# A change to a kernel

A Trainium2 kernel in raw Bass. Each change is traced through the code before it is run; then its result is given, and at the end why.

## The inputs

From the reference program:

~~~python
D_MODEL = 1024
BATCH = 1
SEQ = 512
DEPTH = 2
GRID_W = 64
Q_BLOCK = 128
ROPE_THETA = 10000.0
EPS = 1e-6
GQA_HEADS = 8
GQA_KV_HEADS = 2
GQA_GROUP = GQA_HEADS // GQA_KV_HEADS
GQA_HEAD_DIM = 64
GQA_WIDTH = GQA_HEADS * GQA_HEAD_DIM
GQA_KV_WIDTH = GQA_KV_HEADS * GQA_HEAD_DIM
MLA_HEADS = 8
MLA_Q_RANK = 256
MLA_KV_RANK = 128
MLA_NOPE_DIM = 64
MLA_ROPE_DIM = 32
MLA_V_DIM = 64
MLA_QK_DIM = MLA_NOPE_DIM + MLA_ROPE_DIM
MLA_WIDTH = MLA_HEADS * MLA_V_DIM
MIX_WIDTH = GQA_WIDTH + MLA_WIDTH
IN_SIZES = (GQA_WIDTH, GQA_KV_WIDTH, GQA_KV_WIDTH, MLA_Q_RANK, MLA_KV_RANK + MLA_ROPE_DIM)
IN_WIDTH = sum(IN_SIZES)
IN_OFFSETS = tuple(int(v) for v in np.cumsum(IN_SIZES)[:-1])
MEM_TOKENS = 256
MEM_HEADS = 4
MEM_HEAD_DIM = 128
MEM_WIDTH = MEM_HEADS * MEM_HEAD_DIM
N_EXPERTS = 16
EXPERT_FF = 512
EC_CAPACITY_FACTOR = 2
CHUNK = 64
D_MIX = D_MODEL
A_WIDTH = D_MIX // 4
A_HEADS = 4
A_HEAD_DIM = A_WIDTH // A_HEADS
A_BLOCK = 128
POOL_WINDOWS = (2, 4, 8, 16)
def setup_inputs(seed=0):
    out = dict(first_inputs(seed))
    for name, value in second_inputs(seed + 1).items():
        if name != "x":
            out[name + "_2"] = value
    return out
def setup_inputs(seed=0):
    import zlib
    import numpy as np
    out = dict(_drawn_inputs(seed))
    spreads = {}
    factors = {'ln_mem': 7.04, 'ln_mem_kv': 4.555, 'a_vnorm_g_2': 4.468, 'conv_b_2': 2.714}
    for name, (base, spread) in spreads.items():
        noise = np.random.default_rng([zlib.crc32(name.encode()), seed]).standard_normal(out[name].shape)
        drawn = base * np.exp(spread * noise) if base else spread * noise
        out[name] = __import__('jax').numpy.asarray(drawn.astype(out[name].dtype))
    for name, factor in factors.items():
        out[name] = (out[name] * factor).astype(out[name].dtype)
    return out
~~~

## The kernel

This version passes the check below. Parts that the changes do not touch are left out, as marked.

~~~python
from contextlib import ExitStack
import concourse.bass as bass
from concourse import mybir
F32 = mybir.dt.float32
F32R = mybir.dt.float32r
ALU = mybir.AluOpType
ACT = mybir.ActivationFunctionType
AX = mybir.AxisListType
EPS = 1e-6
KB = 1024
NT = 4
D = 1024
NSTAGE = 6
NW = 3
LAG = 5
V1 = dict(ln_mix=(0, 8), ln_mem=(8, 8), ln_mem_kv=(16, 8), ln_ffn=(24, 8), qn=(32, 1), kn=(33, 1),
          mla_q=(34, 2), mla_kv=(36, 1), on=(37, 8))
NV1 = 45
V2 = dict(norm1=(0, 8), a_vnorm=(8, 2), b_scale=(10, 2), c_norm=(12, 4), norm2=(16, 8),
          conv_w=(24, 132), conv_b=(156, 44))
NV2 = 200
NV = 2 * (NV1 + NV2)
# ... lines 23 to 25 left out
    def __init__(self, eng):
        self.eng, self.used, self.val = eng, False, None
class DTok:
    def __init__(self, sem, val):
        self.sem, self.val = sem, val
class Prog:
    NAMES = ("pe", "act", "dve", "pool", "sp")
    def __init__(self, nc, ctx):
        self.nc, self.ctx = nc, ctx
        self.q = {e: [] for e in self.NAMES}
        self.sems = {e: ctx.enter_context(nc.semaphore(f"s_{e}")) for e in self.NAMES if e != "sp"}
        self.dsems, self.dcount = {}, {}
    def op(self, eng, fn, *waits):
        t = Tok(eng)
        if eng == "pool" and fn is not None:
            waits = waits + tuple(self.last("pool"))
        self.q[eng].append((fn, self.flat(waits), t))
        return t
    def flat(self, waits):
        out = []
        for w in waits:
            if w is None:
                continue
            if isinstance(w, (list, tuple)):
                out += self.flat(w)
            else:
                if isinstance(w, Tok):
                    w.used = True
                out.append(w)
        return out
    def dma(self, eng, sem, fn, *waits):
        if sem not in self.dsems:
            self.dsems[sem] = self.ctx.enter_context(self.nc.semaphore(f"d_{sem}"))
            self.dcount[sem] = 0
        self.dcount[sem] += 16
        t = DTok(sem, self.dcount[sem])
        self.q[eng].append((fn, self.flat(waits), t))
        return t
    def last(self, *engs):
        out = []
        for e in engs:
            for fn, _, t in reversed(self.q[e]):
                if fn is not None and isinstance(t, Tok):
                    out.append(t)
                    break
        return out
# ... lines 72 to 100 left out
    def __init__(self, ap):
        self.ap, self.held, self.free = ap, False, []
def build(nc, x_in, mem_in, wpk, wg, wu, wd, vecs_in, c0_in, rope1_in, rope2_in, dtab_in, pool_in, sgu_in,
          fing_in, out):
    ctx = ExitStack()
    with ctx:
        P = Prog(nc, ctx)
        B0 = 16512
        names = [0]
        def at(name, off, shape, dt=F32):
            names[0] += 1
            return nc.alloc_sbuf_tensor_at(f"{name}_{names[0]}", shape, dt, offset=B0 + off)
        OX, OH, OA, OST, OWH, OWL, OT, OC = (k * KB for k in (0, 16, 48, 136, 160, 172, 184, 196))
        banks = [Bank(ctx.enter_context(nc.psum_tensor(f"ps{i}", [128, 512], F32))) for i in range(8)]
        turn = [0]
        def bank():
            for _ in range(8):
                b = banks[turn[0] % 8]
                turn[0] += 1
                if not b.held:
                    b.held = True
                    return b
            raise RuntimeError("no bank")
        def release(b, *toks):
            b.held, b.free = False, list(toks)
# ... lines 126 to 136 left out
        st = at("st", oc, [128, 256])
# ... lines 138 to 140 left out
        RT = c0[:, C_RT:C_RT + 128]
# ... lines 142 to 144 left out
        mhalf = c0[:, C_MH:C_MH + 16]
        def pe_mm(o, l, r, start, stop, *w, skip=False):
            return P.op("pe", lambda e: e.matmul(o, l, r, start=start, stop=stop, skip_group_check=skip), *w)
        def pe_tr(o, i, *w, n=128):
            return P.op("pe", lambda e: e.transpose(o, i, ident[0:n, 0:n]), *w)
        def act(o, i, f=ACT.Copy, *w, **kw):
            return P.op("act", lambda e: e.activation(o, i, f, **kw), *w)
        def tt(o, a, b, op, *w, eng="dve"):
            return P.op(eng, lambda e: e.tensor_tensor(o, a, b, op), *w)
        def ts(o, a, s1, op0, *w, s2=None, op1=None, eng="dve"):
            if op1 is None:
                return P.op(eng, lambda e: e.tensor_scalar(o, a, s1, None, op0), *w)
            return P.op(eng, lambda e: e.tensor_scalar(o, a, s1, s2, op0, op1), *w)
        def stt(o, a, s, b, op0, op1, *w, eng="dve"):
            return P.op(eng, lambda e: e.scalar_tensor_tensor(out=o, in0=a, scalar=s, in1=b, op0=op0, op1=op1), *w)
        def cp(o, i, *w, eng="dve"):
            return P.op(eng, lambda e: e.tensor_copy(o, i), *w)
        def f(ap):
            return ap.bitcast(F32)
# ... lines 164 to 166 left out
        NCH = wpk.shape[0]
        cs = dict(cur=0, loaded=0, split=0, limit=NCH, wfree=None)
        ch_dma, ch_split, ch_rel = {}, {}, {}
        def ch_load(*w):
            i = cs["loaded"]
            if i >= min(NCH, cs["limit"]):
                return
            cs["loaded"] += 1
            s = stage[i % NSTAGE]
            ch_dma[i] = P.dma("sp", f"st{i % NSTAGE}", lambda e: e.dma_start(s[:, :], wpk[i]),
                              ch_split.get(i - NSTAGE), *w)
# ... lines 178 to 191 left out
        def chunk():
            i = cs["cur"]
            cs["cur"] += 1
            while cs["split"] <= i + 2:
                if not ch_do_split():
                    break
            assert cs["split"] > i
            return i, whi[i % NW], wlo[i % NW], ch_split[i]
        def ch_done(i, tok):
            ch_rel[i] = tok
# ... lines 202 to 215 left out
        def tm(acts, atoks, ntile, emit_out, before={}):
            K = len(acts)
            bs = [bank() for _ in range(ntile)]
            for c in range(K // 2):
# ... lines 220 to 222 left out
                for m in range(ntile):
                    if (c, m) in before:
                        before[c, m]()
                    for kk in range(2):
# ... lines 227 to 229 left out
                        for n, (l, r) in enumerate(((a, h), (a, lo), (al, h))):
                            t = pe_mm(bs[m].ap[:, :], l, r, k == 0 and n == 0, k == K - 1 and n == 2, tk,
                                      bs[m].free if k == 0 else None, atoks[k])
                    if c == K // 2 - 1:
                        emit_out(m, bs[m], t)
                ch_done(i, t)
        def parts(hi, lo, n):
            return [(hi[:, k, :], lo[:, k, :]) for k in range(n)]
        def rsqrt(col, n, *w):
            a = ts(st[:, col:col + n], st[:, col:col + n], EPS, ALU.add, *w, eng="pool")
            return tt(st[:, col:col + n], st[:, col:col + n], mhalf[:, 0:n] if n <= 16 else None, ALU.pow, a, eng="pool")
        xt = [[], [], [], []]
        sst = [[], [], [], []]
        stfree = {}
        def squares(m, h, junk, *w):
            return act(junk, x[:, m, h * 512:(h + 1) * 512], ACT.Square, *w, scale=1.0 / 32.0,
                       accum_out=st[:, 4 * h + m:4 * h + m + 1])
        def row_scale(m):
            o = st[:, 8 + m:9 + m]
            a = ts(o, st[:, m:m + 1], EPS, ALU.add, sst[m], s2=st[:, 4 + m:5 + m], op1=ALU.add, eng="pool")
            return tt(o, o, mhalf[:, 0:1], ALU.pow, a, eng="pool")
        def norm_row(m, free):
            r = row_scale(m)
            return ts(xn[:, m, :], x[:, m, :], st[:, 8 + m:9 + m], ALU.mult, r, xt[m], free)
        def to_features(src, stoks, ntile, gcol, hi, lo, dfree):
            toks = []
            N = ntile * 128
# ... lines 257 to 261 left out
            for k, b in enumerate(bs):
                g = vecs[:, gcol + k:gcol + k + 1]
                a = act(hi[:, k, 0:N], b.ap[:, 0:N], ACT.Copy, b.t, dfree, scale=g)
                d = stt(lo[:, k, 0:N], b.ap[:, 0:N], g, f(hi[:, k, 0:N]), ALU.mult, ALU.subtract, a, b.t, dfree)
                release(b, a, d)
                toks.append([a, d])
            return toks, t
        def two(src, hi, lo, stok, dfree, eng="dve"):
            a = act(hi, src, ACT.Copy, stok, dfree)
            d = tt(lo, src, f(hi), ALU.subtract, a, stok, dfree, eng=eng)
            return [a, d]
        def stat(tiles, toks, rhs, col, n, *w):
            b = bank()
            for m in range(NT):
                for i, s in enumerate(tiles):
                    t = pe_mm(b.ap[:, m * n:(m + 1) * n], s[:, m * 128:(m + 1) * 128], rhs, i == 0,
                              i == len(tiles) - 1, toks[i], b.free)
            return b, t
        def spread(col, n, ind, then):
            def rows():
                rb, fr = rbs.pop(0)
                d = cp(rb[:, :].rearrange("p (a f) -> p a f", a=NT * n),
                       st[:, col:col + NT * n].unsqueeze(2).to_broadcast([128, NT * n, 128 // n]), ind, fr)
                def turned():
                    b = bank()
                    for m in range(NT):
                        t = pe_mm(b.ap[:, m * 128:(m + 1) * 128], rb[:, m * 128:(m + 1) * 128], ident, True, True, d,
                                  b.free if m == 0 else None)
                    rbs.append((rb, t))
                    stfree[col] = t
                    then(b, t)
# ... lines 293 to 295 left out
        def barrier():
            return P.last("pe", "act", "dve", "pool")
        def add_to_x(m, h, b, t):
            o = x[:, m, h * 512:(h + 1) * 512]
            d = tt(o, o, b.ap[:, :], ALU.add, t, xt[m])
            a = squares(m, h, b.ap[:, :], d)
            release(b, a)
            return d, a
        def residual(h, ahead=True):
            def go(m, b, t):
                if h == 0:
                    newx[m], news[m] = [], []
                d, a = add_to_x(m, h, b, t)
                newx[m].append(d)
                news[m].append(a)
                if h == 1:
                    xt[m], sst[m] = newx[m], news[m]
                    if ahead:
                        norm_ahead(m)
            return go
        newx, news = {}, {}
        xnt = {}
        def norm_ahead(m):
            if m == 0:
                xnt["free"] = barrier()
            else:
                xnt[m - 1] = norm_row(m - 1, xnt["free"])
            if m == NT - 1:
                xnt[m] = norm_row(m, xnt["free"])
        later = []
        def tick():
            cur = later[:]
            del later[:]
            for fn in cur:
                fn()
        def flush():
            while later:
                tick()
# ... lines 334 to 337 left out
        for j in range(NSTAGE):
            ch_load()
        rope_d = [P.dma("sp", "rope", lambda e, i=i, t=t: e.dma_start(t[:, :], rope1_in[i]))
                  for i, t in enumerate((cosg, sing, mcs))]
        for m in range(NT):
            sst[m] = [squares(m, h, xn[:, m, h * 512:(h + 1) * 512], xt[m]) for h in range(2)]
            xnt[m] = None
        for e in ("pe", "act", "dve", "pool"):
            P.op(e, None, cd)
        for m in range(NT):
            xnt[m] = norm_row(m, sst[m])
        for _ in range(2):
            ch_do_split()
        def attention(pairs, nk, Pr, PT, done, ptfree):
            KT = nk // 128
            U = [(p, h, qt) for p in range(len(pairs)) for h in range(len(pairs[p])) for qt in range(NT)]
            per = len(pairs[0]) * NT
            s1, s2 = {}, {}
            prfree, sfree = {}, {}
            nP, nPT = len(Pr), len(PT)
            def S(u):
                p, h, qt = U[u]
                terms, v, tok, vtok, scale = pairs[p][h]
                b = bank()
                for n, (q, k) in enumerate(terms):
                    t = pe_mm(b.ap[:, 0:nk], q[:, qt * 128:(qt + 1) * 128], k, n == 0, n == len(terms) - 1, tok, b.free)
                c = 64 + 4 * (u % 8)
                mx = P.op("dve", lambda e: e.tensor_reduce(st[:, c:c + 1], b.ap[:, 0:nk], AX.X, ALU.max), t,
                          sfree.get(u - 8))
                ng = ts(st[:, c + 1:c + 2], st[:, c:c + 1], -scale, ALU.mult, mx)
                pr = Pr[u % nP]
                ex = act(pr, b.ap[:, 0:nk], ACT.Exp, ng, t, prfree.get(u - nP), bias=st[:, c + 1:c + 2], scale=scale,
                         accum_out=st[:, c + 2:c + 3])
                release(b, ex, mx)
                s1[u] = ex
            def N(u):
                c = 64 + 4 * (u % 8)
                pr = Pr[u % nP]
                rc = P.op("dve", lambda e: e.reciprocal(st[:, c + 3:c + 4], st[:, c + 2:c + 3]), s1[u])
                nm = ts(pr, pr, st[:, c + 3:c + 4], ALU.mult, rc, s1[u])
                sfree[u] = nm
                s2[u] = nm
            pt_tok = {}
            def T(u):
                p, h, qt = U[u]
                g = u // NT
                b = bank()
                pr = Pr[u % nP]
                for kt in range(KT):
                    t = pe_tr(b.ap[:, kt * 128:(kt + 1) * 128], pr[:, kt * 128:(kt + 1) * 128], s2[u],
                              b.free if kt == 0 else None)
                prfree[u] = t
                o = PT[g % nPT][:, :, qt * 128:(qt + 1) * 128]
                i = b.ap[:, 0:nk].rearrange("p (k q) -> p k q", k=KT)
                e = act(o, i, ACT.Copy, t, ptfree.get(g - nPT))
                release(b, e)
                pt_tok.setdefault(g, []).append(e)
            def PV(p):
                b = bank()
                hs = pairs[p]
                for kt in range(KT):
                    for h in range(len(hs)):
                        g = p * len(hs) + h
                        v, vtok = hs[h][1](kt), hs[h][3]
                        o = b.ap[64 * h:64 * h + 64, :] if len(hs) == 2 else b.ap[:, :]
                        t = pe_mm(o, v, PT[g % nPT][:, kt, :], kt == 0, kt == KT - 1, pt_tok[g], vtok, b.free)
                for h in range(len(hs)):
                    ptfree[p * len(hs) + h] = t
                done(p, b, t)
            for i in range(len(U) + LAG):
                if i < len(U):
                    S(i)
                if 0 <= i - 1 < len(U):
                    N(i - 1)
                tick()
                if i - LAG >= 0 and (i - LAG) % per == per - 1 and (i - LAG) // per < len(pairs):
                    PV((i - LAG) // per)
                if 0 <= i - 3 < len(U):
                    T(i - 3)
        def mixer(l, bar):
            vo = l * NV1
            A = lambda name, off, shape, dt=F32: at(name, OA + off, shape, dt)
            qs = [A(f"qs{i}", (16 + 2 * i if i < 4 else 2 * i) * KB, [128, 512], F32R) for i in range(8)]
            kh = [A(f"kh{i}", (4, 24)[i] * KB, [128, 512], F32R) for i in range(2)]
            kl = [A(f"kl{i}", (6, 26)[i] * KB, [128, 512], F32R) for i in range(2)]
            vg = A("vg", 28 * KB, [128, 4, 128])
            ckh = A("ckh", 30 * KB, [128, 1, 512], F32R)
            ckl = A("ckl", 32 * KB, [128, 1, 512], F32R)
            krope = A("krope", 34 * KB, [128, 512])
            cqh = A("cqh", 36 * KB, [128, 2, 512], F32R)
            cql = A("cql", 40 * KB, [128, 2, 512], F32R)
            vm = A("vm", 44 * KB, [128, 4, 512])
            Pr = [A(f"Pr{i}", 52 * KB + 2 * KB * i, [128, 512]) for i in range(4)]
            PT = [A(f"PT{i}", (60, 68, 34)[i] * KB, [128, 4, 512]) for i in range(3)]
            slot = [OA + 76 * KB, OA + 80 * KB, OA + 84 * KB, OA + 44 * KB, OA + 48 * KB]
# ... lines 433 to 444 left out
            def proj(slot):
                b, t = fm(hT, ht)
                c = act(raw[slot][:, :], b.ap[:, :], ACT.Copy, t, rawfree.get(slot), bar)
                s = act(sq[slot][:, :], b.ap[:, :], ACT.Square, t, sqfree.get(slot), rawfree.get(slot), bar)
                release(b, c, s)
                return c, s
            def scale_stat(b, t, col, n, mul):
                m = ts(st[:, col:col + NT * n], b.ap[:, 0:NT * n], mul, ALU.mult, t, stfree.get(col),
                       s2=EPS, op1=ALU.add)
                release(b, m)
                return tt(st[:, col:col + NT * n], st[:, col:col + NT * n], mhalf[:, 0:NT * n], ALU.pow, m, eng="pool")
            def lat(slots, toks, col, gcol, hi, lo, scale, out):
                def st1():
# ... lines 458 to 461 left out
                    def fin(b2, t2):
                        for i, s in enumerate(slots):
                            w = stt(tmp[i][:, :], raw[s][:, :], vecs[:, gcol + i:gcol + i + 1], b2.ap[:, :], ALU.mult,
                                    ALU.mult, t2, toks[i][0], tmpfree.get(i))
                            rawfree[s] = w
                            k = two(tmp[i][:, :], hi[:, i, :], lo[:, i, :], w, bar)
                            tmpfree[i] = k
                            out.append(k)
                        release(b2, w)
# ... lines 471 to 481 left out
            release(b, a1, a2)
            a3 = tt(krope[64:96, :], krope[64:96, :], tmp[2][64:96, :], ALU.add, a1, a2)
            tmpfree[2] = a3
            krt = act(krope[96:128, :], krope[64:96, :], ACT.Copy, a3, bar)
            tick()
            def head_tile(slot, col, gcol, j, toks):
                c, s = proj(slot)
                tick()
                def st1():
                    b, t = stat([sq[slot][:, :]], [s], b64, col, 2)
                    r = scale_stat(b, t, col, 2, 1.0 / 64)
                    def st2(b2, t2):
# ... lines 494 to 496 left out
                        def st3():
                            b3 = bank()
                            t3 = pe_mm(b3.ap[:, :], RT, raw[slot][:, :], True, True, w, b3.free)
                            d1 = tt(sq[slot][:, :], b3.ap[:, :], sing[:, :], ALU.mult, t3, t, rope_d)
                            release(b3, d1)
                            d2 = tt(raw[slot][:, :], raw[slot][:, :], cosg[:, :], ALU.mult, w, t3, rope_d, eng="pool")
                            d3 = tt(raw[slot][:, :], raw[slot][:, :], sq[slot][:, :], ALU.add, d1, d2)
                            def st4():
                                for g in range(2):
# ... lines 506 to 508 left out
                                    if j is None:
                                        hs = [act(kh[g][r_, :], src, ACT.Copy, d3, bar, trl) for r_ in (r, o)]
                                        ls = [tt(kl[g][r_, :], src, f(kh[g][r, :]), ALU.subtract, hs[0], bar, trl)
                                              for r_ in (r, o)]
                                    else:
                                        y = qs[2 * j + g]
                                        hs = [act(y[r, :], src, ACT.Copy, d3, bar, trl)]
                                        ls = [tt(y[o, :], src, f(y[r, :]), ALU.subtract, hs[0], bar, trl)]
                                    toks.extend(hs + ls)
                                rawfree[slot] = [d3, toks[:]]
# ... lines 519 to 534 left out
            def turn_v():
                b = bank()
                for m in range(NT):
                    t = pe_tr(b.ap[:, m * 128:(m + 1) * 128], vT[:, m * 128:(m + 1) * 128], va, b.free)
                vgt.append(act(vg[:, :, :], b.ap[:, :].rearrange("p (m v) -> p m v", m=4), ACT.Copy, t, bar))
                release(b, vgt[0])
# ... lines 541 to 644 left out
            qkdone = [None, None]
            attention(pairs, 512, [p[:, :] for p in Pr], PT, done, {-1: [latent_done] + P.last("pool")})
            abar = barrier()
            acts = parts(ygh, ygl, 4) + parts(hTh, hTl, 8)[4:]
            class Lazy:
                def __getitem__(self, k):
                    assert yt[k] is not None
                    return yt[k]
            rows, turned = memory_prep(l, abar)
            def more():
                flush()
                rows()
# ... lines 657 to 660 left out
        def memory_prep(l, bar):
            vo = l * NV1
            A = lambda name, off, shape, dt=F32: at(name, OA + off, shape, dt)
# ... lines 664 to 670 left out
            def rows():
                for m in range(2):
                    c = 12 + m
                    a = act(mj[:, m, :], mx[:, m, :], ACT.Square, md[m], bar, scale=1.0 / 32.0, accum_out=st[:, c:c + 1])
                    r = rsqrt(c, 1, a)
                    out.append(ts(mj[:, m, :], mx[:, m, :], st[:, c:c + 1], ALU.mult, r, a))
            def turned():
                mt, _ = to_features(mj, out, 2, vo + V1["ln_mem_kv"][0], mTh, mTl, bar)
                return parts(mTh, mTl, 8), mt
            return rows, turned
        def memory(l, bar, prep):
            vo = l * NV1
            A = lambda name, off, shape, dt=F32: at(name, OA + off, shape, dt)
            qT = A("qT", 16 * KB, [128, 4, 512])
            kT = A("kT", 24 * KB, [128, 4, 256])
            V = A("V", 28 * KB, [128, 2, 512])
            Pr = [A(f"mP{i}", 32 * KB + KB * i, [128, 256]) for i in range(4)]
            PT = [A(f"mPT{i}", 36 * KB + 4 * KB * i, [128, 2, 512]) for i in range(3)]
            mT, mt = prep
# ... lines 690 to 700 left out
            def vout(m, b, t):
                vt.append(act(V[:, m, :], b.ap[:, :], ACT.Copy, t, bar))
                release(b, vt[-1])
# ... lines 704 to 714 left out
            def done(p, b, t):
                a = act(hTh[:, p, :], b.ap[:, :], ACT.Copy, t, hdone)
                d = tt(hTl[:, p, :], b.ap[:, :], f(hTh[:, p, :]), ALU.subtract, a, t, hdone)
                release(b, a, d)
                ot.append([a, d])
            attention(pairs, 256, [p[:, :] for p in Pr], PT, done, {})
            tm(hT[0:4], ot, NT, residual(0))
            tm(hT[0:4], ot, NT, residual(1))
            return early, early_d
        def expert_chunks(l):
            out = []
            for j in range(8):
                for kc in range(4):
                    for src in (wg, wu):
                        for e in (2 * j, 2 * j + 1):
                            out.append(src[l, e, kc * 256:(kc + 1) * 256, :].rearrange("(k p) n -> p k n", p=128))
                for k in range(4):
                    for e in (2 * j, 2 * j + 1):
                        out.append(wd[l, e, k * 128:(k + 1) * 128, :])
            return out
        def moe(l, bar, early):
            vo = l * NV1
            A = lambda name, off, shape, dt=F32: at(name, OA + off, shape, dt)
# ... lines 738 to 744 left out
            hT = A("hT", 30 * KB, [128, 4, 128])
            xin = [A(f"xin{i}", (32 + 4 * i) * KB, [128, 8, 128]) for i in range(2)]
            Sel = [A(f"Sel{i}", (40 + 2 * i) * KB, [128, 4, 128], F32R) for i in range(2)]
            th = A("th", 46 * KB, [128, 512])
            slots = early[0] + [A(f"wq{i}", (48 + 4 * i) * KB, [128, 1024]) for i in range(4)]
            slots += [stage[(cs["limit"] + i) % NSTAGE] for i in range(NSTAGE)]
            slots += [at(f"wr{i}", OWL + 4 * KB * (1 + i), [128, 1024]) for i in range(2)]
            slots += [at(f"wt{i}", OH + 4 * KB * i, [128, 1024]) for i in range(8)]
            T = lambda name, off, shape, dt=F32: at(name, OT + off, shape, dt)
            SelT.append(T("SelT2", 8 * KB, [128, 512], F32R))
            work = T("work", 2 * KB, [16, 512])
            mask = T("mask", 4 * KB, [16, 512])
            cum = T("cum", 6 * KB, [16, 512])
            ones = T("ones", 8 * KB, [16, 512])
            aff = T("aff", 10 * KB, [128, 4, 16])
            posT = T("posT", 10 * KB + 256, [128, 4, 16])
            lg = T("lg", 10 * KB + 512, [128, 4, 16])
            m8 = T("m8", 11 * KB, [16, 8])
            lgT = T("lgT", 6 * KB, [16, 512])
            chunks = expert_chunks(l)
            ld = dict(n=6, c=0)
            cdma = dict(enumerate(early[1]))
            NS = len(slots)
            assert (len(chunks) - NS) % NS == 10
            def load(free):
                i = ld["n"]
                ld["n"] += 1
                s, src = slots[i % NS], chunks[i]
                d = s[:, :] if src.ndim == 2 else s[:, :].rearrange("p (k n) -> p k n", k=2)
                cdma[i] = P.dma("sp", f"ms{i % NS}", lambda e: e.dma_start(d, src), free)
            def wchunk():
                i = ld["c"]
                ld["c"] += 1
                return i, slots[i % NS], cdma[i]
            def wdone(i, t):
                if ld["n"] < len(chunks):
                    load(t)
                elif i < len(chunks) - NS + NSTAGE:
                    cs["limit"] = NCH
                    ch_load(t)
                elif l == 1 and i == len(chunks) - 4:
                    lnf[:] = [slots[i % NS], P.dma("sp", "lnf", lambda e: e.dma_start(lnf[0][:, :], fing_in[0]), t)]
            lnf = [None, None]
# ... lines 788 to 802 left out
            for _ in range(8):
                load(P.last("pe", "act", "dve"))
            z1 = P.op("pool", lambda e: e.memset(ones[:, :], 1.0), bar)
            xp = []
            for m in range(NT):
                a = act(xnh[:, m, :], xn[:, m, :], ACT.Copy, xnt[m], router)
                xp.append([a, tt(xnl[:, m, :], xn[:, m, :], f(xnh[:, m, :]), ALU.subtract, a, trl, eng="pool")])
            v = b.ap[:, 0:64].rearrange("p (m e) -> p m e", m=4)
            mx = P.op("dve", lambda e: e.tensor_reduce(st[:, 16:20], v, AX.X, ALU.max), t)
            def bc(ap):
                return ap.unsqueeze(2).to_broadcast([128, 4, 16])
            sb = tt(lg[:, :, :], v, bc(st[:, 16:20]), ALU.subtract, mx, t, bar)
            release(b, sb)
            ex = act(lg[:, :, :], lg[:, :, :], ACT.Exp, sb)
            sm = P.op("dve", lambda e: e.tensor_reduce(st[:, 20:24], lg[:, :, :], AX.X, ALU.add), ex)
            rc = P.op("dve", lambda e: e.reciprocal(st[:, 24:28], st[:, 20:24]), sm)
            af = tt(aff[:, :, :], lg[:, :, :], bc(st[:, 24:28]), ALU.mult, rc, ex)
            b = bank()
            for m in range(NT):
                t = pe_tr(b.ap[0:16, m * 128:(m + 1) * 128], aff[:, m, :], af, b.free)
            w = cp(work[:, :], b.ap[0:16, :], t, bar)
            release(b, w)
            for _ in range(8):
                w = P.op("dve", lambda e: e.max(m8[:, :], work[:, :]), w)
                w = P.op("dve", lambda e: e.match_replace(work[:, :], m8[:, :], work[:, :], -1.0), w)
            w = ts(mask[:, :], work[:, :], 0.0, ALU.is_lt, w)
            w = P.op("dve", lambda e: e.tensor_tensor_scan(cum[:, :], ones[:, :], mask[:, :], 0.0, ALU.mult, ALU.add),
                     w, z1)
            w = tt(cum[:, :], cum[:, :], mask[:, :], ALU.mult, w)
            b = bank()
            for m in range(NT):
                t = pe_tr(b.ap[:, m * 16:(m + 1) * 16], cum[:, m * 128:(m + 1) * 128], w, b.free, n=16)
            pt = cp(posT[:, :, :], b.ap[:, 0:64].rearrange("p (m e) -> p m e", m=4), t)
            release(b, pt)
            sel_t, selT_t, xin_t, y_t = {}, {}, {}, {}
            sel_free, xin_free, y_free = {}, {}, {}
            def select(j):
                s4 = Sel[j % 2][:, :, :].rearrange("p m (e s) -> p m e s", e=2)
                sel_t[j] = []
                for e in range(2):
                    pb = posT[:, :, 2 * j + e:2 * j + e + 1].to_broadcast([128, 4, 64])
                    ib = iota.unsqueeze(1).to_broadcast([128, 4, 64])
                    sel_t[j].append(tt(s4[:, :, e, :], pb, ib, ALU.is_equal, pt, sel_free.get(j - 2), bar))
            def gather(j):
                for half in range(2):
                    b = bank()
                    o = slice(half * 512, half * 512 + 512)
                    for m in range(NT):
                        for n, xs in enumerate((xnh, xnl)):
                            t = pe_mm(b.ap[:, :], Sel[j % 2][:, m, :], xs[:, m, o], m == 0 and n == 0,
                                      m == NT - 1 and n == 1, sel_t[j], xp[m], b.free)
                    e = act(xg[:, o], b.ap[:, :], ACT.Copy, t, xg_free[0], bar)
                    release(b, e)
                    xg_t[half] = e
            def turn(j):
                tks = []
                for half in range(2):
                    b = bank()
                    for fi in range(4):
                        ft = 4 * half + fi
                        t = pe_tr(b.ap[:, fi * 128:(fi + 1) * 128], xg[:, ft * 128:(ft + 1) * 128], xg_t[half], b.free)
                    gc = vo + V1["ln_ffn"][0] + 4 * half
                    g = vecs[:, gc:gc + 4].unsqueeze(2).to_broadcast([128, 4, 128])
                    d = tt(xin[j % 2][:, 4 * half:4 * half + 4, :], b.ap[:, :].rearrange("p (a s) -> p a s", a=4), g,
                           ALU.mult, t, xin_free.get(j - 2), bar)
                    release(b, d)
                    tks.append(d)
                xg_free[0] = t
                b = bank()
                for m in range(NT):
                    t = pe_mm(b.ap[:, 0:2], f(Sel[j % 2][:, m, :]), aff[:, m, 2 * j:2 * j + 2], m == 0, m == NT - 1,
                              sel_t[j], af, b.free)
                gc = 32 + j % 2
                gt = [cp(st[64 * e:64 * e + 64, gc:gc + 1], b.ap[64 * e:64 * e + 64, e:e + 1], t, y_t.get(j - 2))
                      for e in range(2)]
                release(b, gt)
                gate_t[j] = gt
                b = bank()
                for m in range(NT):
                    t = pe_tr(b.ap[:, m * 128:(m + 1) * 128], f(Sel[j % 2][:, m, :]), sel_t[j], b.free)
                sel_free[j] = t
                e = act(SelT[j % 3][:, :], b.ap[:, :], ACT.Copy, t, y_free.get(j - 3), pt, bar)
                release(b, e)
                xin_t[j], selT_t[j] = tks, e
            hfree = [None]
            act_t, gate_t = {}, {}
            xg_free, xg_t = [None], [None, None]
            def gate_up(j):
                G, U = bank(), bank()
                for kc in range(4):
                    for o in (G, U):
                        A_, B_ = wchunk(), wchunk()
                        for kk in range(2):
                            k = 2 * kc + kk
                            for r0_, (i, s, d) in ((0, A_), (64, B_)):
                                t = pe_mm(o.ap[r0_:r0_ + 64, :], xin[j % 2][:, k, r0_:r0_ + 64],
                                          s[:, kk * 512:(kk + 1) * 512], k == 0, k == 7, d, xin_t[j], o.free)
                        wdone(A_[0], t)
# ... lines 901 to 903 left out
                a = act(th[:, :], G.ap[:, :], ACT.Tanh, G.t, hfree[0], bar, scale=0.5)
                d = stt(th[:, :], th[:, :], 1.0, G.ap[:, :], ALU.add, ALU.mult, a)
                release(G, d)
                d = stt(hact[:, :], th[:, :], 0.5, U.ap[:, :], ALU.mult, ALU.mult, d, U.t, hfree[0], bar)
# ... lines 908 to 910 left out
            def tact(j):
                b = bank()
                for fi in range(4):
                    t = pe_tr(b.ap[:, fi * 128:(fi + 1) * 128], hact[:, fi * 128:(fi + 1) * 128], act_t[j], b.free)
                e = act(hT[:, :, :], b.ap[:, :].rearrange("p (a s) -> p a s", a=4), ACT.Copy, t, hfree[0], bar)
                release(b, e)
                hT_t[j] = e
            def down(j):
                Ys = [bank(), bank()]
                for k in range(4):
                    A_, B_ = wchunk(), wchunk()
                    for h in range(2):
                        for r0_, (i, s, d) in ((0, A_), (64, B_)):
                            t = pe_mm(Ys[h].ap[r0_:r0_ + 64, :], hT[:, k, r0_:r0_ + 64], s[:, h * 512:(h + 1) * 512],
                                      k == 0, k == 3, d, hT_t[j], Ys[h].free)
                    wdone(A_[0], t)
# ... lines 927 to 929 left out
                for h in range(2):
                    o = slice(h * 512, (h + 1) * 512)
                    gc = st[:, 32 + j % 2:33 + j % 2]
                    e = act(Yh[j % 2][:, o], Ys[h].ap[:, :], ACT.Copy, t, gate_t[j], y_free.get(j - 2), bar, scale=gc)
                    d = stt(Yl[j % 2][:, o], Ys[h].ap[:, :], gc, f(Yh[j % 2][:, o]), ALU.mult, ALU.subtract, e, t,
                            gate_t[j], y_free.get(j - 2), pt)
                    release(Ys[h], e, d)
                    es += [e, d]
                y_t[j] = es
            def scatter(j):
                for m in range(NT):
                    new, ns = [], []
                    for h in range(2):
                        b = bank()
                        for n, y in enumerate((Yh, Yl)):
                            t = pe_mm(b.ap[:, :], SelT[j % 3][:, m * 128:(m + 1) * 128],
                                      y[j % 2][:, h * 512:(h + 1) * 512], n == 0, n == 1, selT_t[j], y_t[j], b.free)
                        if j == 7:
                            d, a = add_to_x(m, h, b, t)
                            ns.append(a)
                        else:
                            o = x[:, m, h * 512:(h + 1) * 512]
                            d = tt(o, o, b.ap[:, :], ALU.add, t, xt[m])
                            release(b, d)
                        new.append(d)
# ... lines 955 to 958 left out
            def last_norms(m):
                if l == 0:
                    norm_ahead(m)
                    return
                for i in ([m - 1] if m else []) + ([m] if m == NT - 1 else []):
                    r = row_scale(i)
                    t = stt(x[:, i, :], x[:, i, :], st[:, 8 + i:9 + i], lnf[0][:, :], ALU.mult, ALU.mult, r, xt[i],
                            sst[i], lnf[1])
                    xt[i] = [t]
                    sst[i] = [squares(i, h, xn[:, i, h * 512:(h + 1) * 512], t, xp, sel_free[7], P.last("pe"))
                              for h in range(2)]
                    norm_ahead(i)
# ... lines 971 to 991 left out
        def mixer2(l, bar):
            vo = 2 * NV1 + l * NV2
            A = lambda name, off, shape, dt=F32: at(name, OA + off, shape, dt)
# ... lines 995 to 1003 left out
            V = A("V", 52 * KB, [128, 4, 512])
# ... lines 1005 to 1069 left out
            def means(j):
                X, a, c = xb[j], ps2[0], ps2[1]
                W = slice(16, 528)
                def sh(ap, r0, r1, n):
                    return ap[r0:r1, 16 - n:528 - n]
# ... lines 1075 to 1085 left out
                def blend():
                    b = bank()
                    t = pe_mm(b.ap[:, :], bw[:, j, :], c[:, W], True, True, d, sgd, b.free)
                    pfree[0] = t
                    gc = vo + V2["b_scale"][0] + j
                    a_ = act(X[:, W], b.ap[:, :], ACT.Copy, t, d, scale=vecs[:, gc:gc + 1])
                    release(b, a_)
                    yf[2 + j] = (X[:, W], a_)
                    if j == 0:
                        later.append(lambda: means(1))
# ... lines 1096 to 1099 left out
            def rot(n, dst, c):
                b3 = bank()
                t3 = pe_mm(b3.ap[:, :], RT, dst, True, True, c, b3.free)
                i = n % 2
                d1 = tt(rt[i][:, :], b3.ap[:, :], sing[:, :], ALU.mult, t3, rfree.get(i), bar)
                release(b3, d1)
                d2 = tt(dst, dst, cosg[:, :], ALU.mult, c, t3)
                d3 = tt(dst, dst, rt[i][:, :], ALU.add, d1, d2)
                rfree[i] = d3
                qk_t[n] = d3
            def intra(h, then):
                toks = []
                r0 = 64 * (h % 2)
                for j in range(4):
                    W = 512 - 128 * j
                    b = bank()
                    t = pe_mm(b.ap[:, 0:W], k[r0:r0 + 64, h // 2, j * 128:(j + 1) * 128], q[r0:r0 + 64, h // 2, j * 128:512],
                              True, True, qk_t[2 * (h // 2)], qk_t[2 * (h // 2) + 1], b.free)
                    d = tt(Ar[h % 2][j][:, :], b.ap[:, 0:W], dt_[:, h, 0:W], ALU.mult, t, dtt, arfree.get(h - 2), trl)
                    release(b, d)
                    toks.append(d)
                later.append(lambda: then(toks))
            arfree = {}
            def pair(p):
                def second(t0):
                    intra(2 * p + 1, lambda t1: values(p, [t0, t1]))
                intra(2 * p, second)
# ... lines 1127 to 1151 left out
                        def scaled(b2, t2):
                            gc = vo + V2["c_norm"][0] + p
                            w = stt(i0[:, :], i0[:, :], vecs[:, gc:gc + 1], b2.ap[:, :], ALU.mult, ALU.mult, t2, d)
                            release(b2, w)
                            w = stt(g[:, p, :], i0[:, :], 0.5, g[:, p, :], ALU.mult, ALU.mult, w, gt[p])
                            ifree[p] = w
                            yf[4 + p] = (g[:, p, :], w)
                            if hdone:
                                part(4 + p)
# ... lines 1161 to 1164 left out
            def part(n):
                src, tok = yf[n]
                yt[n] = two(src, hTh[:, n, :], hTl[:, n, :], tok, hdone)
# ... lines 1168 to 1178 left out
            def vout(m, b, t):
                vt.append(act(V[:, m, :], b.ap[:, :], ACT.Copy, t, bar))
                release(b, vt[-1])
# ... lines 1182 to 1188 left out
                def turn(n=n, dst=dst, c=c):
                    rot(n, dst, c)
                    if n % 2:
                        later.append(lambda: pair(n // 2))
# ... lines 1193 to 1216 left out
                def __getitem__(self, i):
                    assert yt[i] is not None, i
                    return yt[i]
# ... lines 1220 to 1231 left out
            def conv(j, dst, fr):
                b, t = fm(hT, ht)
                w = [vecs[:, vo + V2["conv_w"][0] + 44 * n + j:vo + V2["conv_w"][0] + 44 * n + j + 1] for n in range(3)]
                bb = vecs[:, vo + V2["conv_b"][0] + j:vo + V2["conv_b"][0] + j + 1]
                c = act(dst[:, :], b.ap[:, :], ACT.Identity, t, fr, bar, bias=bb, scale=w[2])
                d = stt(dst[:, 1:512], b.ap[:, 0:511], w[1], dst[:, 1:512], ALU.mult, ALU.add, c, t)
                d = stt(dst[:, 2:512], b.ap[:, 0:510], w[0], dst[:, 2:512], ALU.mult, ALU.add, d)
                release(b, d)
                return d
# ... lines 1241 to 1258 left out
            def final(m):
                r = row_scale(m)
                t = stt(xn[:, m, :], x[:, m, :], st[:, 8 + m:9 + m], fg[:, :], ALU.mult, ALU.mult, r, xt[m], fd,
                        P.last("pe"))
                od.append(P.dma("sp", f"out{m}", lambda e: e.dma_start(out[m * 128:(m + 1) * 128, :], xn[:, m, :]), t))
            def close(m, b, t):
                go(m, b, t)
                if m:
                    final(m - 1)
# ... lines 1268 to 1282 left out
def _consts(np):
    c0 = np.zeros((128, NC0), np.float32)
    c0[:, C_ID:C_ID + 128] = np.eye(128)
    R = np.zeros((128, 128), np.float32)
# ... lines 1287 to 1297 left out
    def axial(rot):
        ad = rot // 2
        inv = (np.float32(10000.0) ** (-np.arange(0, ad, 2, dtype=np.float32) / np.float32(ad))).astype(np.float32)
        row, col = (t // 64).astype(np.float32), (t % 64).astype(np.float32)
        return np.concatenate([row[:, None] * inv, col[:, None] * inv], axis=1).astype(np.float32)
    rope1 = np.zeros((3, 128, 512), np.float32)
    a = axial(64).T
    rope1[0] = np.tile(np.cos(a), (4, 1))
    rope1[1] = np.tile(np.sin(a), (4, 1))
    a = axial(32).T
    rope1[2, 64:96] = np.tile(np.cos(a), (2, 1))
# ... lines 1309 to 1312 left out
    rope2 = np.stack([np.tile(np.cos(a), (4, 1)), np.tile(np.sin(a), (4, 1))]).astype(np.float32)
# ... lines 1314 to 1326 left out
def kernel(**inputs):
# ... lines 1328 to 1331 left out
    I = {k: np.asarray(v) for k, v in inputs.items()}
    def fmc(w):
        return w.reshape(-1, 128, w.shape[1]).transpose(1, 0, 2).reshape(128, -1)
    def tmc(w):
        return [fmc(w[256 * c:256 * c + 256, 512 * h:512 * h + 512]) for h in range(w.shape[1] // 512)
                for c in range(w.shape[0] // 256)]
    def cols(w, *ns):
        return [fmc(w[:, n:n + 128]) for n in ns]
# ... lines 1340 to 1369 left out
    def vec(a):
        vs.append(a.reshape(-1, 128).T)
# ... lines 1372 to 1400 left out
    for name, a in order.items():
        a = np.ascontiguousarray(a)
        arrays[f"in_{name}"] = a
        args.append(nc.dram_tensor(f"in_{name}", a.shape, _mybir.dt.from_np(a.dtype), kind="ExternalInput").ap())
    args.append(nc.dram_tensor("out_0", (512, 1024), F32, kind="ExternalOutput").ap())
# ... lines 1406 to 1409 left out
~~~

## The check

Each version is built for the chip and then run in the instruction-level simulator with its race detector on. The run must end, and the outputs must be finite and agree with the reference within bounds. A version can fail by a data race, a semaphore race, a deadlock, NaN or inf, wrong values, a read of memory that it has not written, or a refusal by the build. The simulator fills memory that was never written with NaN and refuses most reads of bytes that still belong to an earlier tile.

## Change 1, to the kernel above

~~~diff
--- before.py
+++ after.py
@@ -353,7 +353,7 @@
             U = [(p, h, qt) for p in range(len(pairs)) for h in range(len(pairs[p])) for qt in range(NT)]
             per = len(pairs[0]) * NT
             s1, s2 = {}, {}
-            prfree, sfree = {}, {}
+            prfree = {}
             nP, nPT = len(Pr), len(PT)
             def S(u):
                 p, h, qt = U[u]
@@ -362,21 +362,23 @@
                 for n, (q, k) in enumerate(terms):
                     t = pe_mm(b.ap[:, 0:nk], q[:, qt * 128:(qt + 1) * 128], k, n == 0, n == len(terms) - 1, tok, b.free)
                 c = 64 + 4 * (u % 8)
+                rc = total(u - 2)
                 mx = P.op("dve", lambda e: e.tensor_reduce(st[:, c:c + 1], b.ap[:, 0:nk], AX.X, ALU.max), t,
-                          sfree.get(u - 8))
+                          s2.get(u - 8))
+                shares(u - 2, rc)
                 ng = ts(st[:, c + 1:c + 2], st[:, c:c + 1], -scale, ALU.mult, mx)
                 pr = Pr[u % nP]
                 ex = act(pr, b.ap[:, 0:nk], ACT.Exp, ng, t, prfree.get(u - nP), bias=st[:, c + 1:c + 2], scale=scale,
                          accum_out=st[:, c + 2:c + 3])
                 release(b, ex, mx)
                 s1[u] = ex
-            def N(u):
+            def total(u):
                 c = 64 + 4 * (u % 8)
-                pr = Pr[u % nP]
-                rc = P.op("dve", lambda e: e.reciprocal(st[:, c + 3:c + 4], st[:, c + 2:c + 3]), s1[u])
-                nm = ts(pr, pr, st[:, c + 3:c + 4], ALU.mult, rc, s1[u])
-                sfree[u] = nm
-                s2[u] = nm
+                return u in s1 and P.op("dve", lambda e: e.reciprocal(st[:, c + 3:c + 4], st[:, c + 2:c + 3]), s1[u])
+            def shares(u, rc):
+                c = 64 + 4 * (u % 8)
+                if u in s1:
+                    s2[u] = ts(Pr[u % nP], Pr[u % nP], st[:, c + 3:c + 4], ALU.mult, rc, s1[u])
             pt_tok = {}
             def T(u):
                 p, h, qt = U[u]
@@ -407,8 +409,8 @@
             for i in range(len(U) + LAG):
                 if i < len(U):
                     S(i)
-                if 0 <= i - 1 < len(U):
-                    N(i - 1)
+                elif i - 2 < len(U):
+                    shares(i - 2, total(i - 2))
                 tick()
                 if i - LAG >= 0 and (i - LAG) % per == per - 1 and (i - LAG) // per < len(pairs):
                     PV((i - LAG) // per)
@@ -760,6 +762,7 @@
             posT = T("posT", 10 * KB + 256, [128, 4, 16])
             lg = T("lg", 10 * KB + 512, [128, 4, 16])
             m8 = T("m8", 11 * KB, [16, 8])
+            affr = T("affr", 11 * KB + 32, [128, 4, 32], F32R)
             lgT = T("lgT", 6 * KB, [16, 512])
             chunks = expert_chunks(l)
             ld = dict(n=6, c=0)
@@ -834,6 +837,9 @@
                 t = pe_tr(b.ap[:, m * 16:(m + 1) * 16], cum[:, m * 128:(m + 1) * 128], w, b.free, n=16)
             pt = cp(posT[:, :, :], b.ap[:, 0:64].rearrange("p (m e) -> p m e", m=4), t)
             release(b, pt)
+            ap = affr[:, :, :].rearrange("p m (e n) -> p m e n", n=2)
+            a = cp(ap[:, :, :, 0], aff[:, :, :], af)
+            ar = tt(ap[:, :, :, 1], aff[:, :, :], f(ap[:, :, :, 0]), ALU.subtract, a)
             sel_t, selT_t, xin_t, y_t = {}, {}, {}, {}
             sel_free, xin_free, y_free = {}, {}, {}
             def select(j):
@@ -870,11 +876,11 @@
                 xg_free[0] = t
                 b = bank()
                 for m in range(NT):
-                    t = pe_mm(b.ap[:, 0:2], f(Sel[j % 2][:, m, :]), aff[:, m, 2 * j:2 * j + 2], m == 0, m == NT - 1,
-                              sel_t[j], af, b.free)
+                    t = pe_mm(b.ap[:, 0:4], Sel[j % 2][:, m, :], affr[:, m, 4 * j:4 * j + 4], m == 0, m == NT - 1,
+                              sel_t[j], ar, b.free)
                 gc = 32 + j % 2
-                gt = [cp(st[64 * e:64 * e + 64, gc:gc + 1], b.ap[64 * e:64 * e + 64, e:e + 1], t, y_t.get(j - 2))
-                      for e in range(2)]
+                gt = [P.op("dve", lambda e_, o=st[64 * e:64 * e + 64, gc:gc + 1],
+                           i=b.ap[64 * e:64 * e + 64, 2 * e:2 * e + 2]: e_.tensor_reduce(o, i, AX.X, ALU.add), t, y_t.get(j - 2)) for e in range(2)]
                 release(b, gt)
                 gate_t[j] = gt
                 b = bank()
~~~

### Trace

1. The diff by hunk.
- Hunk 1 drops `sfree`.
- Hunk 2 replaces `N` by `total` (DVE reciprocal, `st` c+2 to c+3) and `shares` (DVE scaling of `Pr[u % nP]`). Both run inside `S(u)` for unit u-2. `mx` waits on `s2.get(u - 8)`.
- Hunk 3 runs `shares(i - 2, total(i - 2))` in the loop tail.
- Hunk 4 adds `affr`, F32R [128, 4, 32], at OT + 11 KiB + 32.
- Hunk 5 adds two DVE instructions, `a` and `ar`, that split `aff` into high and low parts in `affr`.
- Hunk 6 makes the gate matmul F32R by F32R into 4 PSUM columns and replaces the `cp` by an add `tensor_reduce`.

2. Does every unit get normalised once, before `T` reads `s2[u]`? Take the memory attention with 4 heads, len(U) = 16, i from 0 to 20.
- i = 0, 1: `total(-2)` and `total(-1)` return False because `u in s1` fails, and `shares` skips on the same test. False never reaches `flat`.
- i = 2: `S(2)` handles unit 0, and `s1[0]` exists.
- i = 3: unit 1 is handled, and `T(0)` finds `s2[0]`.
- i = 15: `S(15)` handles unit 13.
- i = 16, 17: the `elif` (14 < 16, 15 < 16) handles units 14 and 15.
- i = 18: 16 < 16 is false, and `T(15)` finds `s2[15]`.

All units are covered, each one trip ahead of its `T`.

3. Read-after-write on DVE. `rc` waits on `s1[u]`, the exp that writes c+2 through `accum_out`. `shares` carries `rc, s1[u]` as waits, so its pointer scalar c+3 and `pr` are semaphore-ordered. `ng` keeps its wait on `mx`. `T` waits on `s2[u]`. The same-engine hazard that the Trainium skill page "VectorE: DVE Perf Modes" warns of, a stale per-partition scalar when no semaphore lies between writer and reader, is closed by these waits.

4. Reuse of the `st` columns, period 8. Unit 8 reuses columns 64 to 67 of unit 0.
- `mx(8)` waits on `s2[0]`, set at i = 2. This is the token that `sfree[0]` used to hold. It follows `ex(0)`, which read column 65 and wrote 66, and `rc(0)`, which read 66.
- `ng(8)` waits on `mx(8)`, and `ex(8)` waits on `ng(8)`.
- `rc(8)` writes column 67, last read by `shares(0)`. It waits on `ex(8)`, which is downstream of `s2[0]`.

Within `S(u)`, units u and u-2 use columns 8 apart modulo 32, so they are disjoint.

5. `Pr` reuse with nP = 4. `ex(4)` writes `Pr[0]` and waits on `prfree.get(0)`, set by `T(0)` at i = 3, before `S(4)`. `T(0)` waits on `s2[0]`. At i = 4 the live buffers are `Pr[0]` (exp), `Pr[2]` (shares) and `Pr[1]` (transpose), three different slots.

6. Is there a cycle? The DVE order per trip is rc(u-2), mx(u), shares(u-2), ng(u). Every wait names a token created earlier in the Python order, and each queue is filled in that order, so the earliest unfinished instruction can always run. Across two attention calls, the last `shares` precedes `T` and `PV` as the old `nm` did. The `bank()` calls are unchanged in number and order.

7. Placement of `affr`. In bytes from OT:
- `lg` covers 10752 to 11008.
- `m8` starts at 11264 and has 8 × 4 = 32 bytes, ending at 11296.
- `affr` starts at 11296 and has 4 × 32 × 4 = 512 bytes, ending at 11808.
- OC is 12288 above OT.

It overlaps no printed `T` tile and starts on a multiple of 32. `wr1` covers OWL + 8 to 12 KiB and ends at OT. Total space does not grow.

8. Who writes `affr` before it is read? `ap[:, :, :, 0]` and `ap[:, :, :, 1]` cover 4 × 16 × 2 = 128 elements on all 128 partitions, the whole tile, under its own name. `a` waits on `af`. `ar` waits on `a` and reads `aff` and the F32 view of what `a` wrote. The matmul waits on `ar`. Neighbours on DVE are `pt` before and `select` after, which touch `posT` and `Sel` only. All SBUF inputs start at partition 0, so the quadrant hang does not apply.

9. Could earlier users of those bytes race with `a`? `a` carries no `bar`, but it waits on `af`, which waits on `ex`, which waits on `sb`, and `sb` carries `bar`. In layer 1 the same chain orders it after layer 0's gate matmuls. Later phases may reuse the range after their own barrier. Whether another phase places a tile or an early DMA in OT + 11296 to 11808 is in lines left out; the verdict does not rest on them.

10. Values of the gate. The column of `affr` for expert e and part n is 2e + n. The slice `4 * j:4 * j + 4` holds hi(2j), lo(2j), hi(2j+1), lo(2j+1). For j = 0 it is 0:4, and for j = 7 it is 28:32, in range. Output partitions 0 to 63 are the slots of expert 2j and reduce columns 0:2. Partitions 64 to 127 reduce columns 2:4. `Sel` is 0 or 1, exact in F32R, and hi + lo restores `aff` as in `two`. The accumulation has `m == 0` as start, in a bank of its own. The lambdas bind `o` and `i` as defaults, so late binding does not collapse the two reductions.

11. Synchronisation of the gate. Both reductions wait on `t` and `y_t.get(j - 2)`, and `release(b, gt)` is kept. The dropped wait on `af` is implied by `ar`. `Sel` reuse still goes through `sel_free[j]`, the last transpose, which follows the gate matmul on PE. The Trainium skill page "TensorE: Matmul & The Clock Gate" states that matmuls complete in program order and that a transpose is a matmul.

12. Legality of the new operands. The matmul has both operands F32R, K = 128, M = 128, N = 4, a contiguous moving run at a 16-byte multiple, and fp32 output at PSUM column 0. Both operands were written with F32R dtype by DVE. The reduction has one PSUM input and an fp32 output, with input and output on the same start partition, 0 or 64. `a` and `ar` write F32R with a step of 2 elements, 4-byte aligned, inside the row, which the element-alignment rule allows. On further builder limits for a strided F32R write or a 4-column F32R matmul the Trainium skill does not say, so some build risk stays.

13. Weighing. No race, cycle, unwritten read or index fault follows from the printed lines. The riskiest new access is `a` writing `affr` without `bar`, closed by `sb = tt(lg[:, :, :], v, bc(st[:, 16:20]), ALU.subtract, mx, t, bar)` through `ex` and `af`. The remaining risks are a build refusal on the F32R operands first, then an unseen overlap in OT. The forecast is a pass.

Verdict before the run: it passes the check (chance of passing: 80 in 100).

### Result

The version passed the check.

## Why change 1 passed

A near version failed with a data race:

~~~text
PsumBankConflict: PSUM bank conflict (core 0): DVE READ(ps6) and the earlier PE WRITE(ps6) both use PSUM bank 6, partitions 0-31, and nothing orders them: the earlier instruction is PE instruction #1601 and engine DVE is only synchronized with PE instructions through #1597.
Prior Instruction I-2351 :  PE Matmult out=[dt.float32@ps6_set+384:[[512, 128], [1, 128]]] in=[dt.float32@c0_5_53_set:[[339, 128], [1, 128]], dt.float32@Sel0_103_151_set+384:[[512, 128], [1, 128]]] start_tensor_calc=True stop_tensor_calc=True is_transpose=True tile_size=(128, 128) tile_position=(0, 0)  update:S[s_pe]++1
[cut]
~~~

From that version to this one:

~~~diff
--- before.py
+++ after.py
@@ -880,7 +880,6 @@
                               sel_t[j], ar, b.free)
                 gc = 32 + j % 2
-                gt = [P.op("dve", lambda e_, e=e: e_.tensor_reduce(st[64 * e:64 * e + 64, gc:gc + 1],
-                                                                   b.ap[64 * e:64 * e + 64, 2 * e:2 * e + 2], AX.X, ALU.add),
-                           t, y_t.get(j - 2)) for e in range(2)]
+                gt = [P.op("dve", lambda e_, o=st[64 * e:64 * e + 64, gc:gc + 1],
+                           i=b.ap[64 * e:64 * e + 64, 2 * e:2 * e + 2]: e_.tensor_reduce(o, i, AX.X, ALU.add), t, y_t.get(j - 2)) for e in range(2)]
                 release(b, gt)
                 gate_t[j] = gt
~~~

The fragile place is the gate reduction in `turn`. `P.op` only stores `fn` in a queue, so a lambda looks up its free names later, and `turn` rebinds `b = bank()` straight after `gate_t[j] = gt` for the `Sel` transposes. This version fixes the operand at creation with the default `i=b.ap[64 * e:64 * e + 64, 2 * e:2 * e + 2]`. The reduction therefore reads the bank written by the gate matmul `t`, on which it waits. The earlier kernel was safe because `cp` received its operands already evaluated.

The near version bound only `e=e` and left `b.ap` in the lambda body, so it read the transposes' bank. The message fits this. I-2351 is a transpose of `Sel0` at +384 into ps6 at +384, which is m = 3 (3 × 128). DVE is synchronized through PE #1597, and #1601 lies four instructions later, matching the four transposes after `t`. The DVE read is not named; it is likely the e = 0 reduction.

The binding rule comes from the code. The bank rule comes from the message, and the Trainium skill page "PSUM — Partial Sum Buffer" agrees: two engines on one bank and quadrant at once raise a collision error and can read wrong data. Neither version was run on a chip.

The trace in hindsight. The forecast was right. Step 10 decided it by noting that `o` and `i` are bound as defaults, but it named only the other danger, "collapse the two reductions". The near version kept `e=e` and failed through the rebound `b`. Step 13 ranked `a` without `bar` as the riskiest access instead.

Step 8 is false in "touch `posT` and `Sel` only": `pt` also reads a PSUM bank and `select` reads `iota`; neither touches `affr`. Step 5 counts three live buffers at i = 4 and omits `Pr[3]`, which still holds unit 3's exp output until `shares(3)` and `T(3)`; it is a fourth, separate slot.

Step 2's len(U) = 16, step 8's `select` as next neighbour and step 9's `bar` rested on left-out lines.

The pass settles, for the build and the simulator only, the F32R doubts of step 12 and the overlap doubt of step 9.

To carry over. When a change replaces a helper such as `cp` by a raw `P.op` lambda that is queued and run later, check every free name in its body, above all `b`, for a later rebinding in the same function.
